# Ordering of the layer-B residual reload into `h` against the prompt-attention pipeline that borrows its storage

A Trainium2 kernel in raw Bass, reviewed for correctness before it was run.

## The reference

~~~python
import math
import jax, jax.numpy as jnp
from jax import lax
import numpy as np
D_MODEL = 1024
BATCH = 1
SEQ = 1024
DEPTH = 2
DEC_BATCH = 8
DEC_SEQ = 16
PAST_LEN = 256
CHUNK = 64
META = 16
N_HEADS = 16
HEAD_DIM = 64
N_KV_A = 2
WINDOW = 128
WIN_CHUNKS = WINDOW // CHUNK
N_KV_B = 1
N_IDX_HEADS = 8
IDX_DIM = 64
TOPK_MAX = 256
Q_BLOCK = 128
D_FF = 2816
CONV_W = 3
NUM_BUCKETS = 32
MAX_DISTANCE = 128
EPS = 1e-6
N_A = (DEPTH + 1) // 2
N_B = DEPTH // 2
QKV_A = (N_HEADS + 2 * N_KV_A) * HEAD_DIM
QKV_B = (N_HEADS + 2 * N_KV_B) * HEAD_DIM
IN_B = QKV_B + N_IDX_HEADS * IDX_DIM + IDX_DIM + N_IDX_HEADS
SPLIT_B = (N_HEADS * HEAD_DIM, (N_HEADS + N_KV_B) * HEAD_DIM, QKV_B,
           QKV_B + N_IDX_HEADS * IDX_DIM, QKV_B + N_IDX_HEADS * IDX_DIM + IDX_DIM)
kernel_name = "hybrid_swa_sink_dsa_convffn_stream_step"
def rms_norm(x, g):
    xf = x.astype(jnp.float32)
    y = xf * lax.rsqrt(jnp.mean(xf * xf, axis=-1, keepdims=True) + EPS)
    return (y * g.astype(jnp.float32)).astype(x.dtype)
def rel_bucket(rel):
    nb = NUM_BUCKETS // 2
    max_exact = nb // 2
    ret = jnp.where(rel > 0, nb, 0)
    n = jnp.abs(rel)
    nf = jnp.maximum(n, 1).astype(jnp.float32)
    large = max_exact + (jnp.log(nf / max_exact) / math.log(MAX_DISTANCE / max_exact)
                         * (nb - max_exact)).astype(jnp.int32)
    large = jnp.minimum(large, nb - 1)
    return ret + jnp.where(n < max_exact, n, large)
def rel_bias(rel, table):
    return table[rel_bucket(rel)].astype(jnp.float32)
def sink_softmax(logits, sink):
    m = jnp.maximum(jnp.max(logits, axis=-1, keepdims=True), sink)
    p = jnp.exp(logits - m)
    return p / (jnp.sum(p, axis=-1, keepdims=True) + jnp.exp(sink - m))
def gqa_dense(q, k, v, bias, sinks=None):
    B, T, H, D = q.shape
    N, KV = k.shape[1], k.shape[2]
    G = H // KV
    qg = q.reshape(B, T, KV, G, D)
    s = jnp.einsum('btcgd,bncd->bcgtn', qg, k).astype(jnp.float32) * D ** -0.5 + bias.reshape(KV, G, T, N)
    if sinks is None:
        p = jax.nn.softmax(s, axis=-1)
    else:
        p = sink_softmax(s, sinks.reshape(KV, G, 1, 1).astype(jnp.float32))
    o = jnp.einsum('bcgtn,bncd->btcgd', p.astype(v.dtype), v)
    return o.reshape(B, T, H * D)
def proj_a(xn, w):
    B, L, _ = xn.shape
    q, k, v = jnp.split(xn @ w, [N_HEADS * HEAD_DIM, (N_HEADS + N_KV_A) * HEAD_DIM], axis=-1)
    return (q.reshape(B, L, N_HEADS, HEAD_DIM), k.reshape(B, L, N_KV_A, HEAD_DIM),
            v.reshape(B, L, N_KV_A, HEAD_DIM))
def proj_b(xn, w):
    B, L, _ = xn.shape
    q, k, v, qi, ki, wi = jnp.split(xn @ w, list(SPLIT_B), axis=-1)
    return (q.reshape(B, L, N_HEADS, HEAD_DIM), k.reshape(B, L, N_KV_B, HEAD_DIM),
            v.reshape(B, L, N_KV_B, HEAD_DIM), qi.reshape(B, L, N_IDX_HEADS, IDX_DIM), ki, wi)
def proj_b_qkv(xn, w):
    B, L, _ = xn.shape
    q, k, v = jnp.split(xn @ w[:, :QKV_B], [N_HEADS * HEAD_DIM, (N_HEADS + N_KV_B) * HEAD_DIM], axis=-1)
    return (q.reshape(B, L, N_HEADS, HEAD_DIM), k.reshape(B, L, N_KV_B, HEAD_DIM),
            v.reshape(B, L, N_KV_B, HEAD_DIM))
def window_attn_prompt(q, k, v, km, vm, sinks, table):
    B, S = q.shape[:2]
    nC = S // CHUNK
    G = N_HEADS // N_KV_A
    pad = WIN_CHUNKS * CHUNK
    band_len = pad + CHUNK
    qb = q.reshape(B, nC, CHUNK, N_KV_A, G, HEAD_DIM)
    def band(t):
        tp = jnp.pad(t, ((0, 0), (pad, 0), (0, 0), (0, 0)))
        tp = tp.reshape(B, nC + WIN_CHUNKS, CHUNK, N_KV_A, HEAD_DIM)
        return jnp.concatenate([tp[:, j:j + nC] for j in range(WIN_CHUNKS + 1)], axis=2)
    kb, vb = band(k), band(v)
    scale = HEAD_DIM ** -0.5
    i = jnp.arange(CHUNK)
    j = jnp.arange(band_len)
    b_band = rel_bias(j[None, :] - pad - i[:, None], table)
    b_band = b_band.transpose(2, 0, 1).reshape(N_KV_A, G, CHUNK, band_len)
    c = jnp.arange(nC)
    valid = (c[:, None] - WIN_CHUNKS + j[None, :] // CHUNK) >= 0
    s_band = jnp.einsum('bnqcgd,bnscd->bncgqs', qb, kb).astype(jnp.float32) * scale + b_band
    s_band = jnp.where(valid[None, :, None, None, None, :], s_band, -jnp.inf)
    mpos = jnp.arange(META) - META
    qpos = jnp.arange(S).reshape(nC, CHUNK)
    b_meta = rel_bias(mpos[None, None, :] - qpos[:, :, None], table)
    b_meta = b_meta.transpose(0, 3, 1, 2).reshape(nC, N_KV_A, G, CHUNK, META)
    s_meta = jnp.einsum('bnqcgd,bmcd->bncgqm', qb, km).astype(jnp.float32) * scale + b_meta
    p = sink_softmax(jnp.concatenate([s_meta, s_band], axis=-1),
                     sinks.reshape(N_KV_A, G, 1, 1).astype(jnp.float32)).astype(v.dtype)
    o = (jnp.einsum('bncgqm,bmcd->bnqcgd', p[..., :META], vm)
         + jnp.einsum('bncgqs,bnscd->bnqcgd', p[..., META:], vb))
    return o.reshape(B, S, N_HEADS * HEAD_DIM)
def window_attn_sample(q, k, v, km, vm, ck, cv, sinks, table):
    T = q.shape[1]
    nbuf = ck.shape[1]
    keys = jnp.concatenate([km, ck, k], axis=1)
    vals = jnp.concatenate([vm, cv, v], axis=1)
    qpos = PAST_LEN + jnp.arange(T)
    kpos = jnp.concatenate([jnp.arange(META) - META, PAST_LEN - nbuf + jnp.arange(nbuf), qpos])
    bias = rel_bias(kpos[None, :] - qpos[:, None], table).transpose(2, 0, 1)
    return gqa_dense(q, keys, vals, bias, sinks)
def sparse_block(q, qi, wi, qpos, k, v, ki, kpos, km, vm, table, topk):
    B, Q = q.shape[:2]
    G = N_HEADS // N_KV_B
    f32 = jnp.float32
    raw = jnp.einsum('bqhe,ble->bqhl', qi, ki).astype(f32) * IDX_DIM ** -0.5
    score = jnp.einsum('bqhl,bqh->bql', jax.nn.relu(raw), wi.astype(f32)) * N_IDX_HEADS ** -0.5
    qchunk = qpos // CHUNK
    adm = (kpos[None, :] // CHUNK) <= qchunk[:, None]
    score = jnp.where(adm[None], score, -jnp.inf)
    _, idx = lax.top_k(score, topk)
    sel_pos = kpos[idx]
    valid = (sel_pos // CHUNK) <= qchunk[None, :, None]
    gather = jax.vmap(lambda t, ii: t[ii])
    ks, vs = gather(k, idx), gather(v, idx)
    qg = q.reshape(B, Q, N_KV_B, G, HEAD_DIM)
    scale = HEAD_DIM ** -0.5
    b_sel = rel_bias(sel_pos - qpos[None, :, None], table)
    b_sel = b_sel.transpose(0, 3, 1, 2).reshape(B, N_KV_B, G, Q, topk)
    s_sel = jnp.einsum('bqcgd,bqncd->bcgqn', qg, ks).astype(f32) * scale + b_sel
    s_sel = jnp.where(valid[:, None, None], s_sel, -jnp.inf)
    mpos = jnp.arange(META) - META
    b_meta = rel_bias(mpos[None, :] - qpos[:, None], table).transpose(2, 0, 1).reshape(N_KV_B, G, Q, META)
    s_meta = jnp.einsum('bqcgd,bmcd->bcgqm', qg, km).astype(f32) * scale + b_meta
    p = jax.nn.softmax(jnp.concatenate([s_meta, s_sel], axis=-1), axis=-1).astype(v.dtype)
    o = (jnp.einsum('bcgqm,bmcd->bqcgd', p[..., :META], vm)
         + jnp.einsum('bcgqn,bqncd->bqcgd', p[..., META:], vs))
    return o.reshape(B, Q, N_HEADS * HEAD_DIM)
def sparse_attn_prompt(q, qi, wi, k, v, ki, km, vm, table):
    B, S = q.shape[:2]
    nb = S // Q_BLOCK
    topk = min(TOPK_MAX, S // 4)
    kpos = jnp.arange(S)
    def blocks(t):
        return jnp.swapaxes(t.reshape((B, nb, Q_BLOCK) + t.shape[2:]), 0, 1)
    def body(args):
        qb, qib, wib, pb = args
        return sparse_block(qb, qib, wib, pb, k, v, ki, kpos, km, vm, table, topk)
    o = lax.map(body, (blocks(q), blocks(qi), blocks(wi), kpos.reshape(nb, Q_BLOCK)))
    return jnp.swapaxes(o, 0, 1).reshape(B, S, N_HEADS * HEAD_DIM)
def conv_ffn(x, left, g, w_gate, w_up, cw, cb, w_down):
    xn = rms_norm(x, g)
    a = xn @ w_gate
    L = x.shape[1]
    ap = jnp.concatenate([left.astype(a.dtype), a], axis=1)
    ac = cb + sum(ap[:, j:j + L] * cw[j] for j in range(CONV_W))
    y = (jax.nn.gelu(ac) * (xn @ w_up)) @ w_down
    return y, ap[:, -(CONV_W - 1):]
def setup_inputs(seed: int = 0) -> dict:
    key = jax.random.key(seed)
    ks = jax.random.split(key, 32)
    f32 = jnp.float32
    nbuf = min(WINDOW, PAST_LEN)
    def nrm(k, shape, scale=1.0):
        return jax.random.normal(k, shape, f32) * scale
    return {
        "x_prompt": nrm(ks[0], (BATCH, SEQ, D_MODEL)),
        "x_sample": nrm(ks[1], (DEC_BATCH, DEC_SEQ, D_MODEL)),
        "cache_meta_k_a": nrm(ks[2], (N_A, DEC_BATCH, META, N_KV_A, HEAD_DIM)),
        "cache_meta_v_a": nrm(ks[3], (N_A, DEC_BATCH, META, N_KV_A, HEAD_DIM)),
        "cache_win_k_a": nrm(ks[4], (N_A, DEC_BATCH, nbuf, N_KV_A, HEAD_DIM)),
        "cache_win_v_a": nrm(ks[5], (N_A, DEC_BATCH, nbuf, N_KV_A, HEAD_DIM)),
        "cache_meta_k_b": nrm(ks[6], (N_B, DEC_BATCH, META, N_KV_B, HEAD_DIM)),
        "cache_meta_v_b": nrm(ks[7], (N_B, DEC_BATCH, META, N_KV_B, HEAD_DIM)),
        "cache_k_b": nrm(ks[8], (N_B, DEC_BATCH, PAST_LEN, N_KV_B, HEAD_DIM)),
        "cache_v_b": nrm(ks[9], (N_B, DEC_BATCH, PAST_LEN, N_KV_B, HEAD_DIM)),
        "cache_kidx_b": nrm(ks[10], (N_B, DEC_BATCH, PAST_LEN, IDX_DIM)),
        "state_conv": nrm(ks[11], (DEPTH, DEC_BATCH, CONV_W - 1, D_FF)),
        "meta_tokens": nrm(ks[12], (META, D_MODEL)),
        "rpe_table": nrm(ks[13], (NUM_BUCKETS, N_HEADS), 0.5),
        "g_attn": 1.0 + nrm(ks[14], (DEPTH, D_MODEL), 0.01),
        "g_ffn": 1.0 + nrm(ks[15], (DEPTH, D_MODEL), 0.01),
        "g_final": 1.0 + nrm(ks[16], (D_MODEL,), 0.01),
        "w_qkv_a": nrm(ks[17], (N_A, D_MODEL, QKV_A), D_MODEL ** -0.5),
        "sinks_a": nrm(ks[18], (N_A, N_HEADS), 0.5),
        "w_o_a": nrm(ks[19], (N_A, N_HEADS * HEAD_DIM, D_MODEL), (N_HEADS * HEAD_DIM) ** -0.5),
        "w_in_b": nrm(ks[20], (N_B, D_MODEL, IN_B), D_MODEL ** -0.5),
        "w_o_b": nrm(ks[21], (N_B, N_HEADS * HEAD_DIM, D_MODEL), (N_HEADS * HEAD_DIM) ** -0.5),
        "w_gate": nrm(ks[22], (DEPTH, D_MODEL, D_FF), D_MODEL ** -0.5),
        "w_up": nrm(ks[23], (DEPTH, D_MODEL, D_FF), D_MODEL ** -0.5),
        "conv_w": nrm(ks[24], (DEPTH, CONV_W, D_FF), CONV_W ** -0.5),
        "conv_b": nrm(ks[25], (DEPTH, D_FF), 0.01),
        "w_down": nrm(ks[26], (DEPTH, D_FF, D_MODEL), D_FF ** -0.5),
    }
def reference(x_prompt, x_sample, cache_meta_k_a, cache_meta_v_a, cache_win_k_a, cache_win_v_a,
              cache_meta_k_b, cache_meta_v_b, cache_k_b, cache_v_b, cache_kidx_b, state_conv,
              meta_tokens, rpe_table, g_attn, g_ffn, g_final, w_qkv_a, sinks_a, w_o_a,
              w_in_b, w_o_b, w_gate, w_up, conv_w, conv_b, w_down):
    B = x_prompt.shape[0]
    T = x_sample.shape[1]
    hp = x_prompt
    hm = jnp.broadcast_to(meta_tokens[None], (B, META, D_MODEL)).astype(x_prompt.dtype)
    hs = x_sample
    mpos = jnp.arange(META) - META
    meta_bias = rel_bias(mpos[None, :] - mpos[:, None], rpe_table).transpose(2, 0, 1)
    nbuf = cache_win_k_a.shape[2]
    win_k_p, win_v_p, meta_k_a_p, meta_v_a_p = [], [], [], []
    k_b_p, v_b_p, kidx_b_p, meta_k_b_p, meta_v_b_p = [], [], [], [], []
    win_k_s, win_v_s, k_b_s, v_b_s, kidx_b_s = [], [], [], [], []
    conv_p, conv_s = [], []
    for i in range(DEPTH):
        xp = rms_norm(hp, g_attn[i])
        xm = rms_norm(hm, g_attn[i])
        xs = rms_norm(hs, g_attn[i])
        if i % 2 == 0:
            ia = i // 2
            w = w_qkv_a[ia]
            q, k, v = proj_a(xp, w)
            qm, km, vm = proj_a(xm, w)
            qs, ks, vs = proj_a(xs, w)
            op = window_attn_prompt(q, k, v, km, vm, sinks_a[ia], rpe_table)
            om = gqa_dense(qm, km, vm, meta_bias, sinks_a[ia])
            osm = window_attn_sample(qs, ks, vs, cache_meta_k_a[ia], cache_meta_v_a[ia],
                                     cache_win_k_a[ia], cache_win_v_a[ia], sinks_a[ia], rpe_table)
            win_k_p.append(k[:, -nbuf:])
            win_v_p.append(v[:, -nbuf:])
            meta_k_a_p.append(km)
            meta_v_a_p.append(vm)
            win_k_s.append(jnp.concatenate([cache_win_k_a[ia], ks], axis=1)[:, -nbuf:])
            win_v_s.append(jnp.concatenate([cache_win_v_a[ia], vs], axis=1)[:, -nbuf:])
            wo = w_o_a[ia]
        else:
            ib = i // 2
            w = w_in_b[ib]
            q, k, v, qi, ki, wi = proj_b(xp, w)
            qm, km, vm = proj_b_qkv(xm, w)
            qs, ks, vs, qis, kis, wis = proj_b(xs, w)
            op = sparse_attn_prompt(q, qi, wi, k, v, ki, km, vm, rpe_table)
            om = gqa_dense(qm, km, vm, meta_bias)
            L = PAST_LEN + T
            osm = sparse_block(qs, qis, wis, PAST_LEN + jnp.arange(T),
                               jnp.concatenate([cache_k_b[ib], ks], axis=1),
                               jnp.concatenate([cache_v_b[ib], vs], axis=1),
                               jnp.concatenate([cache_kidx_b[ib], kis], axis=1),
                               jnp.arange(L), cache_meta_k_b[ib], cache_meta_v_b[ib],
                               rpe_table, min(TOPK_MAX, L // 4))
            k_b_p.append(k)
            v_b_p.append(v)
            kidx_b_p.append(ki)
            meta_k_b_p.append(km)
            meta_v_b_p.append(vm)
            k_b_s.append(ks)
            v_b_s.append(vs)
            kidx_b_s.append(kis)
            wo = w_o_b[ib]
        hp = hp + op @ wo
        hm = hm + om @ wo
        hs = hs + osm @ wo
        zeros = jnp.zeros((B, CONV_W - 1, D_FF), hp.dtype)
        fp, cp = conv_ffn(jnp.concatenate([hm, hp], axis=1), zeros, g_ffn[i], w_gate[i], w_up[i],
                          conv_w[i], conv_b[i], w_down[i])
        hm = hm + fp[:, :META]
        hp = hp + fp[:, META:]
        fs, cs = conv_ffn(hs, state_conv[i], g_ffn[i], w_gate[i], w_up[i], conv_w[i], conv_b[i], w_down[i])
        hs = hs + fs
        conv_p.append(cp)
        conv_s.append(cs)
    return (rms_norm(hp, g_final), rms_norm(hs, g_final),
            jnp.stack(win_k_p), jnp.stack(win_v_p), jnp.stack(meta_k_a_p), jnp.stack(meta_v_a_p),
            jnp.stack(k_b_p), jnp.stack(v_b_p), jnp.stack(kidx_b_p),
            jnp.stack(meta_k_b_p), jnp.stack(meta_v_b_p), jnp.stack(conv_p),
            jnp.stack(win_k_s), jnp.stack(win_v_s), jnp.stack(k_b_s), jnp.stack(v_b_s),
            jnp.stack(kidx_b_s), jnp.stack(conv_s))
_drawn_inputs = setup_inputs
def setup_inputs(seed=0):
    import zlib
    import numpy as np
    out = dict(_drawn_inputs(seed))
    spreads = {}
    factors = {'g_attn': 2.943, 'g_ffn': 2.876, 'g_final': 5.714, 'sinks_a': 7.798, 'conv_b': 3.336}
    for name, (base, spread) in spreads.items():
        noise = np.random.default_rng([zlib.crc32(name.encode()), seed]).standard_normal(out[name].shape)
        drawn = base * np.exp(spread * noise) if base else spread * noise
        out[name] = __import__('jax').numpy.asarray(drawn.astype(out[name].dtype))
    for name, factor in factors.items():
        out[name] = (out[name] * factor).astype(out[name].dtype)
    return out
~~~

## The kernel before

This version failed with a data race:

~~~text
RaceCondition: Single-core race (core 0)
WRITE(h) without proper synchronization with prior op READ(ptb_b) which is DVE instruction #2241, but this WRITE is only synchronized with DVE instructions through #2240. The current op is SDMA packets on HWDGE queue of SP (qSPDynamicHW) engines 0,1,2,3,4,5,6,7,8,9,10,11,12,13,14,15 (#435 on engine 0).
Prior Instruction I-18562 : DVE TensorTensor wait:S[pair_output_lo_done]>=126 out=[dt.float32@o_scaled_set+128:[[256, 128], [1, 128]]] in=[dt.float32@ps_out_set:[[512, 128], [1, 128]], dt.float32@ptb_b_set+128:[[1536, 128], [1, 128]]] op=AluOpType.mult  update:S[pair_output_scaled]++1
Current Instruction I-582 :  SP DMACopy out=[dt.float32@h_set+7020:[[9360, 128], [1, 1170]]] in=[dt.float32@residual_park_set+7020:[[9360, 128], [1, 1170]]] queue=qSPDynamicHW mode=Copy oob_is_err=True cce_op=AluOpType.bypass single_packet=False ant_dge_precooked=True  update:S[residual_back6]+=16
~~~

Parts that the change does not touch are left out, as marked.

~~~python
from contextlib import ExitStack
import numpy as np
import concourse.bass as bass
from concourse import mybir
F32 = mybir.dt.float32
F32R = mybir.dt.float32r
I32 = mybir.dt.int32
I16 = mybir.dt.int16
U16 = mybir.dt.uint16
BF16 = mybir.dt.bfloat16
ALU = mybir.AluOpType
ACT = mybir.ActivationFunctionType
P = 128
D_MODEL = 1024
SEQ = 1024
META = 16
DEC_BATCH = 8
DEC_SEQ = 16
PAST = 256
CHUNK = 64
WINDOW = 128
HEADS = 16
HD = 64
KV_A = 2
IDX_HEADS = 8
TOPK = 256
TOPK_S = (PAST + DEC_SEQ) // 4
D_FF = 2816
CONV_W = 3
BUCKETS = 32
WIDE = 2
EPS = 1e-6
BIG = 1e30
KT = D_MODEL // P
FT = D_FF // P
SAMPLE = DEC_BATCH * DEC_SEQ
MAIN = META + SEQ
T = MAIN + SAMPLE + 2
NCH = 3
CH = T // NCH
QT = SEQ // P
GA = 2 + MAIN + DEC_BATCH * (2 + DEC_SEQ)
BAND = 2 * P
FLEN = 384
SUB = DEC_BATCH * (2 + DEC_SEQ)
CW = META + BAND
XBW = 2 * (META + SEQ)
BUCKET_STARTS = (8, 12, 16, 23, 32, 46, 64, 91)
ACT_COLS = (5, 4, 6)
DVE_COLS = (3, 2, 1, 0)
# ... lines 51 to 78 left out
def build(nc, a, out):
    with ExitStack() as ctx:
        def sem(name):
            return ctx.enter_context(nc.semaphore(name))
        def sb(name, shape, dt=F32, at=None):
            return (at or ctx).enter_context(nc.sbuf_tensor(name, shape, dt))
        def region(size, *layouts):
            got = {}
            for layout in layouts:
                with ExitStack() as st:
                    used = 0
                    for name, shape, dt in layout:
# ... lines 91 to 94 left out
                        t = st.enter_context(nc.sbuf_tensor(name, shape, dt))
# ... lines 96 to 100 left out
        bias_dram = nc.dram_tensor("bias_rows", (HEADS, P, FLEN), F32).ap()
        park_dram = nc.dram_tensor("residual_park", (P, KT * T), F32).ap()
        wi_dram = nc.dram_tensor("index_weights_sample", (SAMPLE, IDX_HEADS), F32).ap()
# ... lines 104 to 117 left out
        FULL = KT * T * 4
# ... lines 119 to 122 left out
        R = rreg["rms_scale"]
# ... lines 124 to 127 left out
        SCW = off
# ... lines 129 to 164 left out
        XH, XL = x12["xh"], x12["xl"]
# ... lines 166 to 192 left out
        def psum(name, shape, at=None):
            return (at or ctx).enter_context(nc.psum_tensor(name, shape, F32))
# ... lines 195 to 227 left out
        QKV_A_W = a["w_qkv_a"][0]
        W_B = a["w_in_b"][0]
# ... lines 230 to 237 left out
        C_WOA = len(chunks)
        for m in range(KT):
            chunks.append(w_cols(a["w_o_a"][0], m * P, P))
        C_FFA = len(chunks)
        C_PB = C_FFA + 3 * FT
        C_WOB = C_PB + len(proj_b)
        C_FFB = C_WOB + KT
# ... lines 245 to 249 left out
        J_PA = 0
        J_WOA = J_PA + len(proj_a)
        J_FFA = J_WOA + KT
        J_PB = J_FFA + 12 * (FT // 2)
        J_WOB = J_PB + len(proj_b)
        J_FFB = J_WOB + KT
        J_FIN = J_FFB + 12 * (FT // 2)
# ... lines 257 to 286 left out
        G_X = 21
        G_LOAD = G_X + 3
        G_KV_A = G_LOAD
        G_ATT_A = G_KV_A + 4
# ... lines 291 to 327 left out
        UA = units_a()
        PLAN_A, G_END_A = plan(UA, G_ATT_A)
        NU_A = len(UA)
        NP_A = sum(u["last"] for u in UA)
# ... lines 332 to 348 left out
        G_CTX_A = G_END_A
        G_KI = G_CTX_A + 6
        G_KIS = G_KI + 2
        G_KV_B = G_KIS + DEC_BATCH
        G_ATT_B = G_KV_B + 3
        UB = units_b()
        PLAN_B, G_END_B = plan(UB, G_ATT_B)
        G_CTX_B = G_END_B
        G_FIN = G_CTX_B + 6
        NU_B = len(UB)
        NP = QT * HEADS // 2
        LAG = 2
# ... lines 361 to 378 left out
        VG = [value_groups(0, 0)]
        VG.append(value_groups(1, len(VG[0])))
        NV = [0, len(VG[0]), len(VG[0]) + len(VG[1])]
        def of_pair(layer, n):
            return [g for g in VG[layer] if g["n"] == n]
        def groups_to(layer, n):
            return NV[layer] + sum(g["n"] <= n for g in VG[layer])
        def thirds(gs):
            a, b = (len(gs) + 2) // 3, (2 * len(gs) + 2) // 3
            return gs[:a], gs[a:b], gs[b:]
        def finished(layer, j):
            g = VG[layer][j - 2 - NV[layer]] if j - 2 >= NV[layer] else None
            return g["n"] if g and g["last"] else None
        def out_bank(layer, n):
            return po if n % 2 == 0 or (layer and n >= 52) else near
        def pt_slot(layer, j):
            if layer == 0:
                k = j % 6
                return x12["pta"][:, k, :] if k < 3 else x4["pta_v"][:, k - 3, :] if k < 5 else x4["pta_s"][:]
            k = (j - NV[1]) % 7
            return hreg["ptb_a"][:, k, :] if k < 2 else hreg["ptb_b"][:, k - 2, :] if k < 5 else x4["ptb_x"][:, k - 5, :]
        SLOTS = (6, 7)
# ... lines 401 to 487 left out
        p_ev = [sem("pair_probs_out0"), sem("pair_probs_out1")]
        p_pv = sem("pair_values_done")
        p_ohi = sem("pair_output_hi_done")
        p_out = sem("pair_output_lo_done")
        p_mul = sem("pair_output_scaled")
        p_sink = sem("pair_sinks_set")
        p_comb = sem("pair_bias_plus_mask_done")
# ... lines 495 to 506 left out
        N_CONST = 6 + 2 + 2 + 32
        NORM_G = (0, 2, 1, 3, 4)
# ... lines 509 to 678 left out
        IX = [(hd, t) for hd in range(IDX_HEADS) for t in range(2, QT)]
        NIX = len(IX)
# ... lines 681 to 701 left out
        CAND = {"sign": 1, "high": 2, "above": 3 + S1, "low": 4 + S1}
        COUNTS = {"sign": 0, "high": 1, "above": 1 + S1, "low": 2 + S1}
        SRCH_OPS = 1 + 3 + 6 + 2 + (1 + 3 * 11) + 1 + 1 + 2 + (1 + 4 * 9) + 2 + 1
# ... lines 705 to 723 left out
        def _(sp):
# ... lines 725 to 766 left out
            for c in range(2):
                load_w(c)
            for l in range(2):
                sp.dma_start(x3["crow"][0:16, l, :], a["state_conv"][l].rearrange("b w f -> (b w) f")).then_inc(const_in, 16)
                sp.dma_start(x3["crow"][16:19, l, :], a["conv_w"][l]).then_inc(const_in, 16)
                sp.dma_start(x3["crow"][19:20, l, :], a["conv_b"][l:l + 1]).then_inc(const_in, 16)
            sp.dma_start(x3["tab"][:], a["rpe_table"]).then_inc(const_in, 16)
            sp.dma_start(x3["bsel"][:], a["c_bucket"]).then_inc(const_in, 16)
            sinks = a["sinks_a"][0:1, :]
            t15 = a["rpe_table"][15:16, :]
            sp.dma_start(sinkn[:], bass.AP(tensor=sinks.tensor, offset=0, ap=[[0, P], [1, HEADS]])).then_inc(const_in, 16)
            sp.dma_start(row15, bass.AP(tensor=t15.tensor, offset=15 * HEADS, ap=[[0, P], [1, HEADS]])).then_inc(const_in, 16)
            for g in range(KV_A):
                for p in range(2):
                    for h2 in range(4):
                        hd = 8 * g + 2 * h2 + p
                        r = slice(64 * p + 16 * h2, 64 * p + 16 * h2 + 16)
                        sp.dma_start(srow[r, g, 0:1], bass.AP(tensor=sinks.tensor, offset=hd, ap=[[0, 16], [1, 1]])).then_inc(const_in, 16)
                        sp.dma_start(srow[r, g, 1:2], bass.AP(tensor=t15.tensor, offset=15 * HEADS + hd, ap=[[0, 16], [1, 1]])).then_inc(const_in, 16)
            load_w(2)
            for c in range(3, C_WOA):
                load_w(c)
            sp.wait_ge(tr_out[1], 12)
            sp.dma_start(bias_dram.rearrange("h p f -> h p f"), x4["brow"][:].unsqueeze(1).to_broadcast([HEADS, P, FLEN])).then_inc(bias_out, 16)
            j = J_PA
            sp.wait_ge(evac[j % 2], j // 2 + 1)
            sp.dma_start(x4["kt0"][64:128, :], x4["kt0"][0:64, :]).then_inc(kdup, 16)
            sp.dma_start(x4["kt1"][0:64, :], x4["kt1"][64:128, :]).then_inc(kdup, 16)
            for c in range(C_WOA, C_WOA + 3):
                load_w(c)
            sp.wait_ge(bias_out, 16)
            S = P * FLEN
            for g in range(KV_A):
                for p in range(2):
                    for h2 in range(4):
                        hd = 8 * g + 2 * h2 + p
                        r = slice(64 * p + 16 * h2, 64 * p + 16 * h2 + 16)
                        for c0, n, o in ((16, 16, 127 + 128), (32, 128, 127)):
                            sp.dma_start(x4["sbias_a"][r, g, c0:c0 + n], bass.AP(
                                tensor=bias_dram.tensor, offset=hd * S + o, ap=[[FLEN - 1, 16], [1, n]])).then_inc(sb_in, 16)
            sp.wait_ge(mm_done, J_WOA)
            wk, wv = out[12][0].rearrange("b w g d -> b w (g d)"), out[13][0].rearrange("b w g d -> b w (g d)")
            ck, cv = a["cache_win_k_a"][0].rearrange("b w g d -> b w (g d)"), a["cache_win_v_a"][0].rearrange("b w g d -> b w (g d)")
            sp.wait_ge(tr_out[0], (G_KV_A + 3) // 2 + (G_KV_A + 3) % 2)
            sp.wait_ge(tr_out[1], (G_KV_A + 4) // 2)
            keep = WINDOW - DEC_SEQ
            mk, mv = a["cache_meta_k_a"][0].rearrange("b w g d -> b w (g d)"), a["cache_meta_v_a"][0].rearrange("b w g d -> b w (g d)")
            def load_stream_a(b):
                s = b % 2
                new = slice(DEC_SEQ * b, DEC_SEQ * (b + 1))
                if b >= 2:
                    sp.wait_ge(pe_tr, kts_group(UA, b - 2) + 1)
                kc = x12["sa_kc"][:, s, :].rearrange("p (g a d) -> p g a d", g=KV_A, a=2)
                kk = x12["sa_k"][:, s, :].rearrange("p (g a d) -> p g a d", g=KV_A, a=2)
                two = lambda x: x.rearrange("t (g d) -> t g d", g=KV_A)
                own = x12["ktok"][new, 1, :]
                for dst, src in ((kc[0:16, :, 0], two(mk[b])), (kc[0:16, :, 1], two(mk[b])),
                                 (kc[16:32, :, 0], two(own)), (kc[16:32, :, 1], two(own)),
                                 (kk[:, :, 0], two(ck[b])), (kk[:, :, 1], two(ck[b]))):
                    sp.dma_start(dst, src).then_inc(sa_in[s], 16)
                if b >= 3:
                    sp.wait_ge(s_pv, 2 * (b - 3) + 4)
                for dst, src in ((x12["sa_vc"][0:16, b % 3, :], mv[b]), (x12["sa_vc"][16:32, b % 3, :], rreg["vsam"][new, :]),
                                 (x12["sa_v"][:, b % 3, :], cv[b])):
                    sp.dma_start(dst, src).then_inc(sv_in[b % 3], 16)
            for b in range(2):
                load_stream_a(b)
            def band(dst, h0, c0, n):
                sp.dma_start(dst, bass.AP(tensor=bias_dram.tensor, offset=h0 * S + 127 + c0,
                                          ap=[[FLEN - 1, P], [2 * S, HEADS // 2], [1, n]])).then_inc(ca_in, 16)
            band(x12["ca"][:, :, 0:BAND], 0, 0, BAND)
            band(x12["ca"][:, :, CW + META:2 * CW], 1, 0, BAND)
            band(first[:, :, 0:P], 0, P, P)
            band(first[:, :, P:CW - P], 0, P - META, META)
            band(first[:, :, CW - P:288], 1, P - META, P + META)
            sp.wait_ge(vbd_zero, 1)
            for g in range(KV_A):
                for r in range(2):
                    sp.dma_start(rreg["vbd"][16 * r:16 * r + 16, g, HD * r:HD * (r + 1)],
                                 x12["vmeta"][:, HD * g:HD * (g + 1)]).then_inc(vbd_in, 16)
            for b in range(2, DEC_BATCH):
                load_stream_a(b)
            for b in range(DEC_BATCH):
                r = slice(DEC_SEQ * b, DEC_SEQ * (b + 1))
                sp.dma_start(wk[b, keep:, :], x12["ktok"][r, 1, :]).then_inc(stores, 16)
                sp.dma_start(wv[b, keep:, :], rreg["vsam"][r, :]).then_inc(stores, 16)
            sp.dma_start(wk[:, 0:keep, :], ck[:, DEC_SEQ:, :]).then_inc(stores, 16)
            sp.dma_start(wv[:, 0:keep, :], cv[:, DEC_SEQ:, :]).then_inc(stores, 16)
            sp.dma_start(out[2][0, 0].rearrange("w g d -> w (g d)"), x12["ktok"][:, 0, :]).then_inc(stores, 16)
            sp.dma_start(out[3][0, 0].rearrange("w g d -> w (g d)"), x12["vtok"][:, QT - 1, :]).then_inc(stores, 16)
            sp.dma_start(out[4][0, 0].rearrange("w g d -> w (g d)"), x12["ktok"][0:META, 2, :]).then_inc(stores, 16)
            sp.dma_start(out[5][0, 0].rearrange("w g d -> w (g d)"), x12["vmeta"][:]).then_inc(stores, 16)
            sp.wait_ge(stores, 16 * 22)
            for c in range(C_WOA + 3, C_FFA):
                load_w(c)
            load_ffn(0, C_FFA)
            for c in range(C_PB, C_PB + 3):
                load_w(c)
            store_ctx(0, G_CTX_A)
            for par in range(2):
                sp.wait_ge(evac[par], (J_PB - par + 1) // 2)
            sp.dma_start(park_dram, h[:].rearrange("p k n -> p (k n)")).then_inc(parked, 16)
            sp.wait_ge(const_in, 16 * N_CONST)
            sp.wait_ge(s_srow, 2)
            sp.dma_start(kth_c[:], a["c_kth"]).then_inc(kth_in, 16)
            sp.wait_ge(ctx_out, 32)
            sp.wait_ge(mm_done, J_PB)
            sp.dma_start(x3["to_stream"][:], a["c_to_stream"]).then_inc(tos_in, 16)
            def load_ki(b):
                if b >= 4:
                    sp.wait_ge(pe_tr, G_KIS + b - 4 + 1)
                src = a["cache_kidx_b"][0, b].rearrange("(a p) d -> p a d", p=P)
                for p in range(2):
                    sp.dma_start(x4["ki_old"][:, b % 4, :, HD * p:HD * (p + 1)], src).then_inc(ki_in[b % 4], 16)
            sp.wait_ge(ss_done, 9)
            for b in range(4):
                load_ki(b)
            for c in range(C_PB + 3, C_PB + 5):
                load_w(c)
            sp.wait_ge(evac[J_PB % 2], J_PB // 2 + 1)
            sp.dma_start(x4["kit2"][64:128, :], x4["kit"][0:64, :]).then_inc(ki_dup, 16)
            for par in range(2):
                g = G_KI + par
                sp.wait_ge(tr_out[g % 2], g // 2 + 1)
            kitok = hreg["kitok"]
            sp.dma_start(wi_dram, kitok[:, 8, HD:HD + IDX_HEADS]).then_inc(wi_out, 16)
            sp.dma_start(out[8][0, 0].rearrange("(a p) d -> p a d", p=P), kitok[:, 0:8, 0:HD]).then_inc(stores, 16)
            sp.dma_start(out[16][0].rearrange("b t d -> (b t) d"), kitok[:, 8, 0:HD]).then_inc(stores, 16)
            sp.wait_ge(wi_out, 16)
            for p in range(2):
                for h2 in range(IDX_HEADS // 2):
                    r0 = 64 * p + 16 * h2
                    sp.dma_start(x3["wi_rows"][r0:r0 + 16, :], bass.AP(
                        tensor=wi_dram.tensor, offset=2 * h2 + p, ap=[[IDX_HEADS, 16], [16 * IDX_HEADS, DEC_BATCH]]),
                        allow_slow_non_contiguous=True).then_inc(wi_in, 16)
            for c in range(C_PB + 5, C_PB + 8):
                load_w(c)
            for b in range(4, DEC_BATCH):
                load_ki(b)
            sp.wait_ge(ix_raw, NIX + DEC_BATCH)
            S = P * FLEN
            for p in range(2):
                for h2 in range(8):
                    for c0, n, o in ((16, 16, 127 + 128), (160, 128, 127)):
                        sp.dma_start(x4["sbias_b"][16 * h2:16 * h2 + 16, p, c0:c0 + n], bass.AP(
                            tensor=bias_dram.tensor, offset=(2 * h2 + p) * S + o, ap=[[FLEN - 1, 16], [1, n]])).then_inc(sbb_in, 16)
            for c in range(C_PB + 8, C_PB + 12):
                load_w(c)
            sp.wait_ge(pe_tr, G_KV_B + 3)
            sp.dma_start(x4["kt2"][64:128, :], x4["kt2"][0:64, :]).then_inc(kb_dup, 16)
            for g in range(G_KV_B + 1, G_KV_B + 3):
                sp.wait_ge(tr_out[g % 2], g // 2 + 1)
            kvtok = hreg["kvtok"]
            for kv, (ip, im, isam) in enumerate(((6, 9, 14), (7, 10, 15))):
                d = slice(HD * kv, HD * (kv + 1))
                sp.dma_start(out[ip][0, 0, :, 0].rearrange("(a p) d -> p a d", p=P), kvtok[:, 0:8, d]).then_inc(stores, 16)
                sp.dma_start(out[im][0, 0, :, 0], kvtok[0:META, 9, d]).then_inc(stores, 16)
                sp.dma_start(out[isam][0, :, :, 0].rearrange("b t d -> (b t) d"), kvtok[:, 8, d]).then_inc(stores, 16)
            def load_stream(b):
                s = b % 3
                if b >= 3:
                    sp.wait_ge(pe_tr, kts_group(UB, b - 3) + 1)
                for dst, src in ((hreg["sb_kc"][0:META, s, 0:HD], a["cache_meta_k_b"][0, b, :, 0]),
                                 (hreg["sb_kc"][0:META, s, HD:], a["cache_meta_k_b"][0, b, :, 0]),
                                 (hreg["sb_k"][:, s, :, 0:HD], a["cache_k_b"][0, b, :, 0].rearrange("(a p) d -> p a d", p=P)),
                                 (hreg["sb_k"][:, s, :, HD:], a["cache_k_b"][0, b, :, 0].rearrange("(a p) d -> p a d", p=P))):
                    sp.dma_start(dst, src).then_inc(kb_in[s], 16)
                if b >= 3:
                    sp.wait_ge(s_pv, NU_A + 2 * (b - 3) + 4)
                for dst, src in ((hreg["sb_vc"][0:META, s, :], a["cache_meta_v_b"][0, b, :, 0]),
                                 (hreg["sb_vc"][META:32, s, :], kvtok[16 * b:16 * b + 16, 8, HD:]),
                                 (hreg["sb_v"][:, s, :, :], a["cache_v_b"][0, b, :, 0].rearrange("(a p) d -> p a d", p=P))):
                    sp.dma_start(dst, src).then_inc(vb_in[s], 16)
            sp.wait_ge(stores, 16 * 30)
            for b in range(3):
                load_stream(b)
            for c in range(C_PB + 12, C_WOB + 3):
                load_w(c)
            sp.wait_ge(srch, SRCH_OPS)
            sp.dma_start(x4["to_rows"][:], a["c_to_rows"]).then_inc(tor_in, 16)
            sp.wait_ge(mm_done, J_WOB)
            sp.dma_start(x12["bb"][:], bass.AP(
                tensor=bias_dram.tensor, offset=127, ap=[[FLEN - 1, P], [S, HEADS], [1, BAND]])).then_inc(bb_in, 16)
            sp.wait_ge(vbd_zero, 2)
            for r in range(2):
                sp.dma_start(rreg["vbd"][16 * r:16 * r + 16, 0, HD * r:HD * (r + 1)], kvtok[0:META, 9, HD:]).then_inc(vbd_in, 16)
            for b in range(3, DEC_BATCH):
                load_stream(b)
            for c in range(C_WOB + 3, C_FFB):
                if c == C_WOB + 5:
                    sp.wait_ge(p_pv, NV[2])
                    for m in range(KT):
                        sp.dma_start(h[:, m, :], park_dram[:, m * T:(m + 1) * T]).then_inc(back[m], 16)
                load_w(c)
            load_ffn(1, C_FFB)
            sp.wait_ge(mm_done, J_FIN - KT)
            gf = a["g_final"]
            sp.dma_start(x12["gfin"][:], bass.AP(tensor=gf.tensor, offset=0, ap=[[0, P], [1, D_MODEL]])).then_inc(gf_in, 16)
            store_ctx(1, G_CTX_B)
            for tt in range(9):
                for g in (G_FIN + 2 * tt, G_FIN + 2 * tt + 1):
                    sp.wait_ge(tr_out[g % 2], g // 2 + 1)
                dst = out[0][0, P * tt:P * (tt + 1), :] if tt < 8 else out[1].rearrange("b t d -> (b t) d")
                sp.dma_start(dst, x12["yt"][:, tt, :]).then_inc(stores, 16)
            sp.wait_ge(stores, 16 * (22 + 8 + 9))
            sp.wait_ge(ctx_out, 64)
        @block.gpsimd
        def _(pool):
            def split(c, n=P, waits=None):
                pool.wait_ge(w_raw[c % 2], 16 * (c // 2 + 1))
                if c >= 3:
                    pool.wait_ge(mm_done, last_job(c - 3) + 1)
                pool.tensor_copy(whi[c % 3][:, :, 0:n], raw[c % 2][:, :, 0:n]).then_inc(w_hi_done, 1)
                pool.wait_ge(w_hi_done, c + 1)
                pool.tensor_tensor(wlo[c % 3][:, :, 0:n], raw[c % 2][:, :, 0:n],
                                   whi[c % 3][:, :, 0:n].bitcast(F32), ALU.subtract).then_inc(w_split, 1)
            def add_squares(m):
                for k in range(1, KT, 2):
                    add_one(m, k)
            def add_one(m, k):
                pool.wait_ge(sq_done, 8 * m + k + 1)
                if k > 1:
                    pool.wait_ge(acc_done, 7 * m + k - 1)
                pool.tensor_tensor(x4["acc"][:], x4["acc"][:], x4["sq0"][:], ALU.add).then_inc(acc_done, 1)
            def split_ffn(c0, m):
                for c in range(c0 - 5, c0 + 4):
                    split(c)
                    if c in (c0 - 4, c0 - 2, c0, c0 + 2):
                        add_one(m, c - c0 + 5)
                with pool.Fori(0, FT // 2 - 1) as i:
                    for k in range(6):
                        c = c0 + 4 + k
                        job = last_job(c - 3)
                        assert last_job(c + 3) - job == 12
                        pool.wait_ge(w_raw[c % 2], 16 * (c // 2 + 1) + 48 * i)
                        pool.nop(nofuse=True)
                        pool.wait_ge(mm_done, job + 1 + 12 * i)
                        pool.nop(nofuse=True)
                        pool.tensor_copy(whi[c % 3][:], raw[c % 2][:]).then_inc(w_hi_done, 1)
                        pool.wait_ge(w_hi_done, c + 1 + 6 * i)
                        pool.nop(nofuse=True)
                        pool.tensor_tensor(wlo[c % 3][:], raw[c % 2][:], whi[c % 3][:].bitcast(F32),
                                           ALU.subtract).then_inc(w_split, 1)
                for c in range(c0 + 64, c0 + 66):
                    split(c)
            def stage_rows(b, base, n):
                pool.wait_ge(mm_done, J_WOB if base else J_WOA)
                for par in range(2):
                    pool.wait_ge(evac[par], ((J_WOB if base else J_WOA) - par + 1) // 2)
                if n >= 4:
                    pool.wait_ge(s_scores, (NU_A if base else 0) + n - 2)
                c = scols(b) if b >= 0 else slice(0, META)
                rows = rreg["q_rows"][:, (b + 2) % 2, :]
                if base:
                    pool.wait_ge(w_split, C_WOB + 3)
                else:
                    pool.wait_ge(w_split, C_WOA + 3)
                if n:
                    pool.wait_ge(s_sink, n if not base else NU_A)
                for p in range(2):
                    i_rows = 2 * (b + 1) + p + (2 * (DEC_BATCH + 1) if base else 0)
                    if i_rows:
                        pool.wait_ge(s_qrows, i_rows)
                    r = slice(64 * p, 64 * p + 64)
                    if base:
                        pool.tensor_copy(rows[r, P * p:P * (p + 1)].rearrange("p (k t) -> p k t", k=KT), q[r, :, c]).then_inc(s_qrows, 1)
                    else:
                        pool.tensor_copy(rows.rearrange("p (g a k t) -> p g a k t", g=KV_A, a=2, t=DEC_SEQ)[r, :, p],
                                               q[r, :, c].rearrange("p (g k) t -> p g k t", g=KV_A)).then_inc(s_qrows, 1)
            def split_output(layer, n):
                t, pr = divmod(n, 8)
                m = NP * layer + n
                o = rreg["o_scaled"][:, n % 2, :]
                pool.wait_ge(p_mul, m + 1)
                pool.tensor_copy(OH[:, pr, cols(t)], o).then_inc(p_ohi, 1)
                pool.wait_ge(p_ohi, m + 1)
                pool.tensor_tensor(XL[:, pr, cols(t)], o, OH[:, pr, cols(t)].bitcast(F32), ALU.subtract).then_inc(p_out, 1)
            def set_sinks(n):
                t, pr = divmod(n, 8)
                pool.wait_ge(p_sc, 1)
                if n >= 3:
                    pool.wait_ge(p_tr, groups_to(0, n - 3))
                c0, step = (0, 545) if t else (128, 289)
                pool.tensor_copy(x12["xa"][:, n % 3, c0:c0 + step + 1:step], sinkn[:, 2 * pr:2 * pr + 2]).then_inc(p_sink, 1)
            def add_masks(n):
                t, pr = divmod(n, 8)
                comb = x12["comb"][:, n % 2, :]
                two = x12["bb"][:, 2 * pr:2 * pr + 2, :]
                if n >= 2:
                    pool.wait_ge(p_min, 2 * (NP + n - 2) + 2)
                if n in (8, 9):
                    pool.memset(comb[:, BAND:BAND + 2 * META], 0.0)
                if t >= 2:
                    pool.wait_ge(srch, tile_masks(t))
                if t == 0:
                    pool.tensor_copy(comb[:, BAND:BAND + 2 * META].rearrange("p (a n) -> p a n", a=2), two[:, :, P - META:P])
                    dst = comb[:, P:P + 320].rearrange("p (a n) -> p a n", a=2)[:, :, 0:P]
                    bias, mask = two[:, :, P:BAND], mask_b(0)[:, META:META + P]
                else:
                    dst = bass.AP(tensor=comb.tensor, offset=comb.offset, ap=[list(comb.ap[0]), [BAND + 2 * META, 2], [1, BAND]])
                    bias, mask = two, mask_b(t)[:, META + far_keys(t):META + far_keys(t) + BAND]
                pool.tensor_tensor(dst, bias, mask.unsqueeze(1).to_broadcast([P, 2, mask.shape[1]]), ALU.add).then_inc(p_comb, 1)
            for c in range(C_WOA):
                split(c)
                if c == 0:
                    add_squares(0)
            for c in range(C_WOA, C_WOA + 3):
                split(c)
            pool.wait_ge(s_srow, 2)
            pool.wait_ge(s_zero, 1)
            for n, u in enumerate(UA):
                if u["kind"] == "stream" and u["g"] == 0:
                    stage_rows(u["b"], 0, n)
                    pool.wait_ge(s_qrows, 2 * (u["b"] + 2))
                pool.wait_ge(pe_tr, UA[n - 3]["t_end"]) if n >= 3 else pool.wait_ge(mm_done, J_WOA)
                pool.tensor_copy(x12["xs_a"][:, n % 3, 0:1], srow[:, u["g"], 2:3]).then_inc(s_sink, 1)
            for n in range(NP + LAG + 1):
                if n < NP:
                    set_sinks(n)
                if n >= LAG + 1:
                    split_output(0, n - LAG - 1)
            split_ffn(C_FFA, 1)
            def scale_rows(i):
                j = J_PB + i
                pool.wait_ge(evac[j % 2], j // 2 + 1)
                dst = x4["kt2"][:] if i == 5 else q[:, i - 6, :]
                pool.tensor_tensor(dst, dst, R[:], ALU.mult).then_inc(p_scaled, 1)
            for i, (kind, c0, n) in enumerate(proj_b):
                if i == 1:
                    add_squares(2)
                split(C_PB + i, n)
                if i - 2 >= 5:
                    scale_rows(i - 2)
            for i in range(len(proj_b) - 2, len(proj_b)):
                split(C_WOB + i - len(proj_b) + 2)
                scale_rows(i)
            split(C_WOB + 2)
            pool.wait_ge(s_zero, 2)
            for n in range(NU_B):
                if n % 2 == 0:
                    stage_rows(UB[n]["b"], 1, n)
            pool.wait_ge(s_qrows, 4 * (DEC_BATCH + 1))
            pool.wait_ge(bb_in, 16)
            pool.wait_ge(masks, 8)
            add_masks(0)
            for n in range(NP + LAG + 1):
                if n + 1 < NP:
                    add_masks(n + 1)
                if n >= LAG + 1:
                    split_output(1, n - LAG - 1)
            split_ffn(C_FFB, 3)
            add_squares(4)
        @block.tensor
        def _(pe):
            def tr_free(g):
                if g >= 2:
                    pe.wait_ge(tr_out[g % 2], g // 2)
            def gemm(c, j, x_hi, x_lo, n=P, gate=None):
                pe.wait_ge(w_split, c + 1)
                if j >= 2:
                    pe.wait_ge(evac[j % 2], j // 2)
                wh, wl = whi[c % 3], wlo[c % 3]
                for k in range(KT):
                    if gate is not None:
                        pe.wait_ge(xl_done, gate + k + 1)
                    for w, x in ((wh, x_hi), (wh, x_lo), (wl, x_hi)):
                        for m in range(NCH):
                            mm = pe.matmul(ps[j % 2][0:n, m, 0:CH], w[:, k, 0:n], x[:, k, m * CH:(m + 1) * CH],
                                           start=(k == 0 and w is wh and x is x_hi), stop=(k == KT - 1 and w is wl))
                mm.then_inc(mm_done, 1)
            def square_sum(m, g):
                pe.wait_ge(acc_done, 7 * (m + 1))
                pe.wait_ge(tr_out[0], (g + 1) // 2)
                pe.wait_ge(tr_out[1], g // 2)
                for i in range(NCH):
                    if i == 2:
                        pe.wait_ge(ss_out, 3 * m + 1)
                    pe.matmul(tb[i % 2][:, 0:CH], mean_w[:], x4["acc"][:, i * CH:(i + 1) * CH],
                              start=True, stop=True).then_inc(ss_done, 1)
            def ffn(c0, j0, m, gu0, g_ctx):
                guh, gul = x3["gu_hi"], x3["gu_lo"]
# ... lines 1148 to 1224 left out
            def prompt(layer, scores, values, meta_values, n_vbd):
# ... lines 1226 to 1242 left out
                def products(g):
# ... lines 1244 to 1246 left out
                    if g["first"]:
                        single = layer and n >= 52
                        if m >= 2 or single:
                            pe.wait_ge(p_mul, m if single else m - 1)
                    bank, slot, tiles = out_bank(layer, n), pt_slot(layer, j), key_tiles(layer, g["t"])
                    for i, b in enumerate(g["blocks"]):
# ... lines 1253 to 1257 left out
                        elif b != "rinv":
                            r, tile = b
                            mm = pe.matmul(bank[HD * r:HD * (r + 1), 0:P], values(n % 8, tile), p,
                                           start=(tile == tiles[0]), stop=False)
                    mm.then_inc(p_pv, 1)
                for n in range(NP + LAG):
                    if n < NP:
                        scores(n)
                    if n >= LAG:
                        gs = of_pair(layer, n - LAG)
                        for i in range(0, len(gs), 2):
                            for g in gs[i:i + 2]:
                                transposes(g)
                            for g in gs[i:i + 2]:
                                if g["j"] - 2 >= NV[layer]:
                                    products(VG[layer][g["j"] - 2 - NV[layer]])
                for g in VG[layer][-2:]:
                    products(g)
# ... lines 1276 to 1499 left out
            def pair_scores_b(n):
# ... lines 1501 to 1531 left out
                else:
                    if n == 56:
                        pe.wait_ge(p_mul, NP + 52)
                        pe.wait_ge(kbd_done, 3)
                    mm = pe.matmul(near[:, 0:2 * META], q[:, pr, cols(t)], rreg["kbd"][:], start=True, stop=True)
# ... lines 1537 to 1601 left out
        def take_pair_probs(eng, copy, layer, g):
            j, bank, slot = g["j"], tb[g["j"] % 2], pt_slot(layer, g["j"])
            eng.wait_ge(p_tr, j + 1)
            if j - SLOTS[layer] >= NV[layer]:
                eng.wait_ge(p_pv, j - SLOTS[layer] + 1)
            old = VG[layer][j - SLOTS[layer] - NV[layer]] if j - SLOTS[layer] >= NV[layer] else None
            if old and old["last"]:
                eng.wait_ge(p_mul, NP * layer + old["n"] + 1)
            w = P * len(g["blocks"])
            copy(slot[:, 0:w], bank[:, 0:w]).then_inc(p_ev[j % 2], 1)
# ... lines 1612 to 1780 left out
        def _(dve):
# ... lines 1782 to 1845 left out
            def prompt(layer, reduce_far, reduce_near, between=None):
                def finish(n):
                    m = NP * layer + n
                    g = of_pair(layer, n)[-1]
                    i = len(g["blocks"]) - 1
                    dve.wait_ge(p_pv, g["j"] + 1)
                    if m >= 2:
                        dve.wait_ge(p_out, m - 1)
                    dve.tensor_tensor(rreg["o_scaled"][:, n % 2, :], out_bank(layer, n)[:, 0:P],
                                      pt_slot(layer, g["j"])[:, P * i:P * (i + 1)], ALU.mult).then_inc(p_mul, 1)
                def part(gs):
                    for g in gs:
# ... lines 1858 to 2096 left out
            def mask_step(c, k, start):
                x = search_cols(c)
                n = x.shape[1]
                A, B = eq[:, 0:n], nth[:, 0:n]
# ... lines 2101 to 2122 left out
            MASK_STEPS = 8
# ... lines 2124 to 2204 left out
OUT_SHAPES = [
# ... lines 2206 to 2213 left out
def kernel(**inputs):
# ... lines 2215 to 2220 left out
    for name, x in given.items():
        x = np.ascontiguousarray(x)
        arrays["in_" + name] = x
        a[name] = nc.dram_tensor("in_" + name, x.shape, mybir.dt.from_np(x.dtype), kind="ExternalInput").ap()
    out = [nc.dram_tensor(f"out_{i}", shape, F32, kind="ExternalOutput").ap() for i, shape in enumerate(OUT_SHAPES)]
# ... lines 2226 to 2229 left out
~~~

## The change

During layer B the residual stream is parked in DRAM and its SBUF storage `h` is lent to attention buffers, among them the probability slots `ptb_a` and `ptb_b`. Before the output projection the SP queue copies the residual back, one copy per `m`. The change makes that reload wait for the last scaling multiply of the pair pipeline instead of the last value matmul, because the multiply reads the reciprocal block out of a probability slot.

~~~diff
--- before.py
+++ after.py
@@ -953,9 +953,9 @@
             for b in range(3, DEC_BATCH):
                 load_stream(b)
             for c in range(C_WOB + 3, C_FFB):
                 if c == C_WOB + 5:
-                    sp.wait_ge(p_pv, NV[2])
+                    sp.wait_ge(p_mul, 2 * NP)
                     for m in range(KT):
                         sp.dma_start(h[:, m, :], park_dram[:, m * T:(m + 1) * T]).then_inc(back[m], 16)
                 load_w(c)
             load_ffn(1, C_FFB)
~~~

## The check

The check is the build for the chip, then a run in the instruction-level simulator with its race detector on. The run must end, and the outputs must be finite and agree with the reference within bounds. The ways it can end:

A. it passes
B. a data race: two accesses to the same memory (SBUF, PSUM or DRAM) that nothing orders, a PSUM bank conflict among them
C. a semaphore race: a wait that different increments can meet, or an increment or clear that is not ordered with a wait and can change what the wait sees
D. deadlock or hang: instructions wait on each other for ever, whether the build finds the cycle, the simulator stops, or the run times out
E. NaN or inf turns up in an output or on the way
F. wrong values: finite, but they differ from the reference by more than the check allows
G. a read of memory that was never written or still holds another tile's data, or an access out of bounds
H. the build refuses the kernel: no space, an operand or instruction that the hardware rules do not allow, or a check of the builder such as low-precision accumulation
I. the chip stops the program with an error

## The review, before the run

**The reported conflict.** `finish(n)` on DVE reads `pt_slot(layer, g["j"])[:, P * i:P * (i + 1)]` after `dve.wait_ge(p_pv, g["j"] + 1)`. The old SP gate, `p_pv >= NV[2]`, therefore opened both that multiply and the reload at once. The report names a DVE instruction waiting on `pair_output_lo_done >= 126`. `finish` waits for `m - 1`, so this is m = 127, the last pair. Its slot is `ptb_b` block 1, which lies under the `m = 6` reload at `h+7020`.

**Count of `p_mul`.** `NP = QT * HEADS // 2` = 8·16/2 = 64, so `2 * NP` = 128. `finish` increments once per pair, and m runs over 0..127 across both layers. `split_output` uses the same numbering with `pool.wait_ge(p_mul, m + 1)`, and PE uses it in `pe.wait_ge(p_mul, NP + 52)`. Value 128 is reached only when the racing multiply completes. In the shown code only DVE increments it, in queue order, so no other increment can satisfy the wait.

**Whether dropping `p_pv` loses an order.** The last `finish` waits on `p_pv` for the last group of pair 63. Groups are numbered by pair, so that value is `NV[2]`. The new gate implies the old one through DVE.
- PE reads of `ptb_a`/`ptb_b` precede that `p_pv`.
- ACT or DVE writes of the slots come through `take_pair_probs` and `p_ev` before PE uses them.
- All earlier DVE reads precede the last multiply in the queue, and its increment marks completion.

The detector already credited the old gate with DVE through #2240 by way of PE, so it follows transitive order.

**Other tenants of `h`.** `kitok` and `kvtok` stores are covered by `sp.wait_ge(stores, 16 * 30)`. The stream tiles `sb_k`, `sb_v` and `sb_vc`, and the `kvtok` copies into `vbd`, feed PE attention work and signal `kb_in`/`vb_in`/`vbd_in`. That PE work should precede the final value group, but the PE waits are in omitted lines. Pool's last two `split_output` calls may still run during the reload. They read `rreg["o_scaled"]` and write `OH` and `XL`. `XL` is in `x12` and `o_scaled` in `rreg`. `OH` is also used in layer A while `h` is live, so it should not be in `h`.

**Reload pieces.** Copies for `m = 0..5` were issued before the reported one without a report. `m = 7` is new ground. `ptb_b` has 1536 columns and may extend into it, but those slots have the same readers. The park write to DRAM precedes the reload through `parked`, whose consumer is in omitted code, and this change leaves that path alone.

**Deadlock.** The final multiply needs `p_pv` and `p_out >= 126`. Pool supplies the latter from `split_output(1, 61)`, ahead of `split_ffn(C_FFB, 3)`. `C_FFB = C_WOB + 8`, so `split_ffn` starts at chunk `C_WOB + 3`, after the whole pair loop. The pair loop needs nothing from chunk `C_WOB + 5`. Chunks `C_WOB + 3` and `+4` reuse raw buffers that pool has split before attention, so SP reaches the gate. DVE's last multiply does not need `back[m]`; residual consumers follow attention. No cycle appears.

**Banks.** For pairs from 52 on, `out_bank` is always `po`, and PE waits `p_mul >= m` before reusing it. The output projection needs `OH`/`XL` for all pairs, which follow `p_mul`, so it should not overwrite `po` early. The failed run had already passed through nearly all of this pipeline.

**Numerics, shapes, build.** One wait, its semaphore and its threshold, is the only edit. No operand, shape or allocation changes, and 128 is a small constant.

**Least trust.** The least certain part is the code after the reload: the `m = 7` copy, the second output projection, the second FFN and the final stores. The failed run stopped before reaching them, and much of that code is not shown. A second race or a value error there would surface only now.

A 0.79, B 0.09, C 0.01, D 0.03, E 0.01, F 0.05, G 0.01, H 0.005, I 0.005.

Forecast: A

## The result

The version passed the check. It also gave the right result on a Trainium2 chip.

## Why

The failed run names both sides of the conflict. The reader is a DVE multiply that waits for `pair_output_lo_done` >= 126. `finish` waits for `m - 1`, so m = 127, the last of 2·64 pairs. The writer is the copy at `h+7020`; a row of `h` holds 8·1170 = 9360 elements, so this is m = 6 of the reload.

**Why the old gate was one instruction short.** `finish` starts after `dve.wait_ge(p_pv, g["j"] + 1)`. For the last group that value is `NV[2]`, the value SP also waited for. One PE increment therefore released both the read of the reciprocal block in `ptb_b` and the overwrite of `h`. The tool agrees: the write was synchronized with DVE through #2240, and the racing read was #2241.

**Why the new gate covers it.** `sp.wait_ge(p_mul, 2 * NP)` waits for 128. The multiply carries `.then_inc(p_mul, 1)`, once per pair, so in the code printed the 128th increment belongs to that last multiply. The Trainium skill's PSUM page says that an increment attached to an engine instruction fires on its completion, so the read of `ptb_b` is finished by then.

**Why giving up `p_pv` loses nothing.** The last multiply itself waited for `NV[2]`. Reaching 128 therefore carries the old order through DVE: the PE reads of the slots, and the evacuations that PE waited for before those reads (its waits on `p_ev` are in omitted lines). The new gate contains the old one and adds the missing instruction.

**The m = 7 copy.** The overlap in the report bounds `ptb_b`. Its columns 128 to 255 meet `h` columns 7020 to 8189, so it starts after column 6764. It is 1536 columns wide, so its last column is 8300 or later, inside m = 7, which begins at 8190. That piece had the same kind of tenant as m = 6. The passing run shows that no further race is reported there.

**Why it does not hang.** Pool already depended on the same count. Its pair loop runs n to `NP + LAG`, and its last `split_output(1, 63)` executes `pool.wait_ge(p_mul, m + 1)` with m = 127. Only after that does `split_ffn(C_FFB, 3)` begin at chunk `C_WOB + 3`. SP's gate stands before `load_w(C_WOB + 5)`, a chunk that Pool cannot reach until 128 has been met. In the run that passed, the reload starts only after the last multiply, so that multiply does not need the reload.

**Slips that would have broken it (not run).**
- `2 * NP - 1` is met by the multiply of m = 126 and leaves the same read open.
- `NP` alone is met at the end of layer A, so it orders nothing in layer B.
- `2 * NP + 1` is never reached by the increments shown, so SP would wait for ever.
- Keeping the `p_pv` wait and adding the `p_mul` wait would be equally safe but redundant.

The two runs differ in this one line: the earlier reports the race and the later passes. They do not show by themselves why each other tenant of `h`, such as the stream tiles, is finished before the reload. Much of that code is left out, and the evidence for it here is the clean detector run.

## On a chip

A simulator pass leaves open whether the completion order it models is the order the hardware keeps between the DVE multiply and the reload DMAs. The Trainium skill's PSUM page supports relying on the attached increment, and the chip run reported above gave the right result. No chip run of the earlier version is shown, so whether the race would have corrupted data there is unknown.

## The review in hindsight

The forecast was right. The deciding step was the count: "Value 128 is reached only when the racing multiply completes", together with "The new gate implies the old one through DVE." These two show that the edit adds the missing instruction without dropping an order already held.

Two places were weaker than the code and the report allowed. "`ptb_b` has 1536 columns and may extend into it" can be settled: an overlap with m = 6 at columns 128 to 255 forces the end of `ptb_b` into m = 7. The deadlock paragraph traced chunks and buffers, but missed the shortest argument: Pool's `split_output(1, 63)` already waits for `p_mul` 128 before the work that consumes the later weights.

The review's statements that the stream work "should precede" the last value group were marked as resting on omitted lines, and the run reported no race on those tiles.

## What to carry to other kernels

When a buffer is lent out and later overwritten, check that the overwrite waits, directly or through a chain, for the completion of every reader and writer of the lent storage. A producer's signal that also releases the last reader does not by itself order that reader and the overwrite. When a wait is replaced rather than added, check that the increment which meets the new threshold comes after a wait on the old value, and that no other increment, counted over all layers, can meet it earlier. A report that says a write "is only synchronized with DVE instructions through" the one before the racing read shows how far the old gate reached on that engine.
